# A change to a kernel

A Trainium2 kernel in raw Bass. Each change is traced through the code before it is run; then its result is given, and at the end why.

## The inputs

From the reference program:

~~~python
D_MODEL = 1024
BATCH = 1
SEQ = 512
DEPTH = 2
CHUNK = 64
N_MIXERS = 2
RWKV_HEAD = 64
RWKV_HEADS = D_MODEL // RWKV_HEAD
DECAY_LORA = 64
AAA_LORA = 64
MV_LORA = 32
GATE_LORA = 160
GN_EPS = 64e-5
CONV_WIDTH = 31
FFN_CONV_WIDTH = 3
D_FF = 2816
MEM_TOKENS = 256
XATTN_HEADS = 4
XATTN_HEAD_DIM = D_MODEL // XATTN_HEADS
NORM_EPS = 1e-6
LN_EPS = 1e-5
DEPTH_2 = 1
Q_BLOCK = 128
GLA_HEADS = 4
GLA_DK = 64
GLA_DV = 128
GLA_LOWRANK = 16
GLA_TAU = 16.0
FOX_HEADS = 8
FOX_HD = 64
CONV_W = 3
EPS = 1e-6
GLA_WIDTH = GLA_HEADS * GLA_DV
FOX_WIDTH = FOX_HEADS * FOX_HD
IN_SPLITS = (GLA_HEADS * GLA_DK, GLA_HEADS * GLA_DK, GLA_WIDTH, GLA_WIDTH, GLA_LOWRANK,
             FOX_WIDTH, FOX_WIDTH, FOX_WIDTH, FOX_HEADS, D_MODEL, D_MODEL)
IN_COLS = sum(IN_SPLITS)
IN_OFFSETS = tuple(int(v) for v in np.cumsum(IN_SPLITS)[:-1])
_drawn_inputs = setup_inputs
def setup_inputs(seed=0):
    out = dict(first_inputs(seed))
    for name, value in second_inputs(seed + 1).items():
        if name != "x":
            out[name + "_2"] = value
    return out
def setup_inputs(seed=0):
    import zlib
    import numpy as np
    out = dict(_drawn_inputs(seed))
    spreads = {}
    factors = {'mem_norm_g': 4.211,
     'norm_xattn_g': 6.365,
     'rwkv_w1': 2.908,
     'rwkv_w2': 2.832,
     'rwkv_ln_b': 3.326,
     'conv_b_in': 4.234,
     'conv_ln_b': 4.352,
     'conv_b_out': 2.736,
     'norm_mix_g_2': 3.566,
     'gla_alpha_b_2': 3.462,
     'gla_out_norm_g_2': 8.0,
     'fox_q_norm_g_2': 8.0,
     'fox_k_norm_g_2': 8.0,
     'gate_b_2': 3.801,
     'norm_ffn_g_2': 12.033,
     'conv_b_2': 16.646,
     'norm_final_g_2': 7.821}
    for name, (base, spread) in spreads.items():
        noise = np.random.default_rng([zlib.crc32(name.encode()), seed]).standard_normal(out[name].shape)
        drawn = base * np.exp(spread * noise) if base else spread * noise
        out[name] = __import__('jax').numpy.asarray(drawn.astype(out[name].dtype))
    for name, factor in factors.items():
        out[name] = (out[name] * factor).astype(out[name].dtype)
    return out
~~~

## The kernel

This version passes the check below. Parts that the changes do not touch are left out, as marked.

~~~python
from contextlib import ExitStack
import numpy as np
import concourse.bass as bass
from concourse import mybir
F32 = mybir.dt.float32
F32R = mybir.dt.float32r
ALU = mybir.AluOpType
ACT = mybir.ActivationFunctionType
AX = mybir.AxisListType
P = 128
D = 1024
KT = D // P
T = 512
MEM = 256
FF = 2816
FT = FF // P
BLOCKS = 8
SLOTS = 4
CH = 64
NCH = T // CH
CONVW = 31
HALF = 256
PETAPS = 7
ODD = 2
# ... lines 25 to 60 left out
NPAR = _c
def constants():
    i = np.arange(P)
    s, t = i[:, None], i[None, :]
    same64 = (s // 64) == (t // 64)
    f = lambda m: m.astype(np.float32)
    common = np.concatenate([f(s == t), np.ones((P, P), np.float32), f(same64)], 1)
    tt = np.arange(64)[None, :]
    ss = s % 64
    core = [(ss // 16 == tt // 16) & (ss < tt),
            (ss // 16 == tt // 16) & (tt < ss),
            (ss // 32 == tt // 32) & (ss // 16 != tt // 16) & (tt < ss),
            (ss // 32 != tt // 32) & (tt < ss),
            ss < tt, ss <= tt, ss == tt]
    scan = np.broadcast_to(f(np.arange(T) % CH != 0)[None, :], (P, T))
    prep = np.zeros((P, 4, 8), np.float32)
# ... lines 77 to 86 left out
    negsel = np.zeros((P, 8, P), np.float32)
    for h in range(8):
        negsel[32 + h, h, :] = -1
    return {
        "c_common": common,
        "c_prep": prep.reshape(P, -1),
        "c_core": np.concatenate([f(m) for m in core], 1),
        "c_post": np.concatenate([bsel.reshape(P, -1), centre], 1),
        "c_hybrid": np.concatenate([scan, gla, fox, negsel.reshape(P, -1)], 1),
    }
CONST_COLS = {"c_common": 3 * P, "c_prep": 4 * 8, "c_core": 7 * CH, "c_post": 5 * P,
              "c_hybrid": T + 2 * P + 8 * P}
class Chain:
    def __init__(self, eng, sem):
        self.eng, self.sem, self.base, self.n, self.at = eng, sem, 0, 0, None
    def step(self, ins):
        ins.then_inc(self.sem, 1)
        self.n += 1
    def wait(self, back=0):
        v = self.base + self.n - back
        self.eng.wait_ge(self.sem, v if self.at is None else self.at + v)
    def enter(self, i, stride):
        self.base, self.n, self.at = self.base + self.n, 0, i * stride
    def leave(self, rounds, stride):
        assert self.n == stride, (self.n, stride)
        self.base, self.n, self.at = self.base + stride * rounds, 0, None
class Placed:
    def __init__(self, first, count, others):
        self.first, self.count, self.others = first, count, others
    def __getitem__(self, key):
        return (self.first if key[1] < self.count else self.others)[key]
class Plan:
    def __init__(self):
        self.total, self.first = {}, {}
    def take(self, stage, **counts):
        for what, n in counts.items():
            self.first[stage, what] = self.total.get(what, 0)
            self.total[what] = self.first[stage, what] + n
    def norm(self, stage, split=True):
        n = KT if split else 0
        self.take(stage, sq=KT, rstd=1, split=n, val=n)
    def __call__(self, stage, what):
        return self.first[stage, what]
def build_program(nc, dram):
    plan = Plan()
# ... lines 132 to 136 left out
    for stage, n in (("ka", 3), ("lora_w", 1), ("kb", 2), ("lora_a", 1), ("kc", 3), ("gate_in", 2), ("w2a2", 16),
                     ("r", 8), ("v", 8), ("g2", 8), ("o", 8)):
        plan.take(stage, tile=n)
# ... lines 140 to 149 left out
            plan.take("cin", tile=16)
# ... lines 151 to 168 left out
    plan.take("fox_norm", sq=8)
    plan.take("gla", sq=4, split=4)
    plan.take("fox", split=4)
    plan.take("branch", tile=16, full=8, split=KT, val=KT)
    plan.take("out2", tile=8, x=KT)
    plan.norm("norm_ffn2")
    plan.take("norm_ffn2", total=1)
# ... lines 176 to 181 stand in the diff
        def size(shape):
            return 4 * int(np.prod(shape[1:]))
        def at(name, shape, dtype, offset):
            assert offset + size(shape) <= nc.sbuf_usable_end, (name, offset)
            return nc.alloc_sbuf_tensor_at(name, shape, dtype, offset=offset)
        def place(name, shape, dtype=F32):
            t = at(name, shape, dtype, cursor[0])
            cursor[0] += (size(shape) + 31) // 32 * 32
            return t
        def sem(name):
            return ctx.enter_context(nc.semaphore(name))
# ... lines 193 to 195 left out
        xt_at = cursor[0]
        xt = place("xt", [P, KT, T + 1])
        act_at = cursor[0]
        act_odd = place("act_odd", [P, KT, T], F32R)
        cursor[0] += 16384 + 256
        uph, upl = (at("up" + n, [P, KT, T], F32R, act_at + 160 + 16384 * j) for j, n in enumerate("hl"))
# ... lines 202 to 213 stand in the diff
        ident, ones, blk64 = (common[:, j * P:(j + 1) * P] for j in range(3))
        b_eps, b_ln, b_gn, b_rn, b_q, b_eps2 = (eps[:, j:j + 1] for j in range(6))
        MU = {"r": 0, "w": 1, "k": 2, "v": 3, "a": 4, "g": 5}
        def x(k):
            return xt[:, k, 1:T + 1]
        def pc(name, k=0):
            c = k + PCOL[name]
            return par[:, c:c + 1] if isinstance(c, int) else par[:, bass.ds(c, 1)]
        cursor[0] = zone
        seqs = place("seqs", [P, 5, 16, 4, CH])
# ... lines 224 to 249 left out
        c_core = place("c_core", [P, 7, CH])
# ... lines 251 to 254 left out
        c_post = at("c_post", [P, 5, P], F32, yx_at)
# ... lines 256 to 258 left out
        cursor[0] = zone
# ... lines 260 to 264 left out
        cursor[0] = zone + 32768
# ... lines 266 to 271 left out
        cursor[0] = yx_at + 2048
        meml = place("meml", [P, KT, MEM], F32R)
        meml_end = cursor[0]
        headh = Placed(at("head_odd", [P, KT, T], F32R, meml_end + 352), ODD,
                       at("headh", [P, KT, T], F32R, meml_end + 512))
        headl = at("headl", [P, KT, T], F32R, zone + 32768)
        cursor[0] = zone
# ... lines 279 to 285 stand in the diff
        cursor[0] = zone + 49152
        ub = place("ub", [P, KT, T])
        glu = place("glu", [P, KT, T])
        cursor[0] = meml_end
        gp = place("gp", [P, KT, T + CONVW - 1])
        diag = [place("diag1", [P, PETAPS, P])]
        cursor[0] = zone + 24576
# ... lines 293 to 295 left out
        cursor[0] = zone
# ... lines 297 to 328 left out
        bank = [psum[:, i, :] for i in range(8)]
# ... lines 330 to 346 left out
        omu_ready, h_ready, part_ready = sem("omu_ready"), sem("h_ready"), sem("part_ready")
        sq_ready, sq_used = sem("sq_ready"), sem("sq_used")
# ... lines 349 to 355 stand in the diff
        bsel_in, kss_ready, rn_ready, bsel_mm, kk_ready = (
            sem(n) for n in ("bsel_in", "kss_ready", "rn_ready", "bsel_mm", "kk_ready"))
# ... lines 358 to 386 left out
        SC = 2
        def numbered(names, per=1, first=()):
# ... lines 389 to 463 left out
        def _(pe):
            pe.sem_inc(units_used, UC)
            pe.sem_inc(sq_used, SC)
            pe.sem_inc(bonus_mm, SC)
# ... lines 468 to 482 left out
            def part(stage, k):
                pe.wait_ge(lo_ready, plan(stage, "split") + k + 1 + SC)
            def dense(stage, source, hi, lo, n=T, units=None, skip=0, also=None):
                u0, t0 = UNIT0[stage] + skip, plan(stage, "tile") + skip
                with pe.Fori(0, (units or dict(STREAM)[stage]) // SLOTS) as i:
                    for s in range(SLOTS):
                        split_unit(i * SLOTS + (u0 + s))
                        free_bank(i * SLOTS + (t0 + s))
                        for k in range(KT):
                            if s == 0:
                                part(source, k)
                            mm = product(bank[(t0 + s) % 4][:, 0:n], (u0 + s) % SLOTS, k,
                                         hi[:, k, 0:n], lo[:, k, 0:n], k == 0, k == KT - 1, rest=rest_at(hi, k))
                        mm.then_inc(units_used, 1)
                        if also:
                            also(i, s)
            def apart(t):
                pe.transpose(bank[t % 4][:, 0:P], ident, ident)
            def tile(stage, j, source, hi, lo, n=T, behind_plain=False):
                u, t = UNIT0[stage] + j, plan(stage, "tile") + j
                split_unit(u)
                free_bank(t)
                if behind_plain:
                    apart(t)
                for k in range(KT):
                    part(source, k)
# ... lines 509 to 514 stand in the diff
            def down(stage, source, hi, lo):
                u0, t0 = UNIT0[stage], plan(stage, "tile")
                with pe.Fori(0, 2) as i:
                    for s in range(4):
                        free_bank(i * 4 + (t0 + s))
                        for k in range(FT):
# ... lines 521 to 525 left out
                            mm = product(bank[(t0 + s) % 4][:, :], (u0 + j) % SLOTS, k % BLOCKS,
                                         hi[:, k, :], lo[:, k, :], k == 0, k == FT - 1)
                            if k % BLOCKS == BLOCKS - 1 or k == FT - 1:
                                mm.then_inc(units_used, 1)
            def norm_sum(stage, n=T):
                for k in range(KT):
                    pe.wait_ge(sq_ready, plan(stage, "sq") + k + 1)
                    pe.matmul(bank[4][:, 0:n], ones, sq[:, k % 2, 0:n], start=(k == 0),
                              stop=(k == KT - 1)).then_inc(sq_used, 1)
            pe.wait_ge(common_in, 16)
            norm_total("norm0")
            for b in (1, 2):
                pe.matmul(bank[b][:, 0:3 * P], ones, common[:, :], start=True, stop=True)
                pe.matmul(bank[b][:, 3 * P:T], ones, ident, start=True, stop=True)
            def mixed(stage, j, name):
                tile(stage, j, "mix" + name, mixh[MIX_TO[name]], mixl[MIX_TO[name]])
            for j in range(3):
                mixed("ka", j, "k")
            pe.wait_ge(h_ready, KT)
            mixed("lora_w", 0, "w")
# ... lines 546 to 563 left out
            def knorm_sum(j):
                pe.wait_ge(sq_ready, plan("knorm", "sq") + j + 1)
                pe.matmul(psum[0:8, 4 + j // 4, :], selk[:, j % 4, :], key_square(j), start=(j % 4 == 0),
                          stop=(j % 4 == 3)).then_inc(sq_used, 1)
# ... lines 568 to 804 left out
            def variance(k):
# ... lines 806 to 808 left out
                pe.matmul(bank[6 + k % 2], blk64, sq[:, k % 2, :], start=True, stop=True).then_inc(var_pe, 1)
# ... lines 810 to 843 left out
            def values_by_token(l):
                for mt in range(2):
                    for c in range(2):
                        for j in range(4):
                            ins = pe.transpose(bank[4 + 2 * mt + c][:, j * P:(j + 1) * P],
                                               vals[:, 4 * c + j, mt * P:(mt + 1) * P], ident)
# ... lines 850 to 856 stand in the diff
                values_by_token(0)
            def attention(l):
# ... lines 859 to 869 left out
                if l == 0:
# ... lines 871 to 874 left out
                    for j in range(4, 8):
                        tile("q0", j, "norm_x0", acth, actl)
                        if j == 5:
# ... lines 878 to 886 stand in the diff
                    scores(0)
                    for j in range(5, 8):
                        tile("q1", j, "norm_x1", headh, headl)
# ... lines 890 to 915 left out
                tile(f"xo{l}", 0, f"heads{l}", headh, headl, behind_plain=True)
                for j in range(1, KT):
                    tile(f"xo{l}", j, f"heads{l}", headh, headl)
# ... lines 919 to 931 stand in the diff
                def taps(k):
                    pe.wait_ge(diag_ready, k - 1)
# ... lines 934 to 940 left out
                def mean(k0, k1):
                    for k in range(k0, k1):
                        pe.wait_ge(u_ready, max(k + 1, 6))
# ... lines 944 to 951 stand in the diff
                    taps(k)
                    for j in (4 + 2 * k, 5 + 2 * k):
                        tile("cin", j, "norm_conv", acth, actl)
# ... lines 955 to 965 left out
            def hybrid():
# ... lines 967 to 970 left out
                pe.matmul(bank[5][:, :], ones, acc_y[:, :], start=True, stop=True).then_inc(sum_mm, 1)
# ... lines 972 to 1184 left out
        def _(act):
            act.sem_inc(evacuated, UC)
            chain = Chain(act, act_chain)
            def hold():
                act.sem_inc(act_held, 1)
# ... lines 1190 to 1216 left out
            def x_is_ready(stage):
                return lambda k: act.wait_ge(x_ready, k + (plan(stage, "x") + 1 + SC))
# ... lines 1219 to 1225 left out
            def mix_high(name, k0, k1):
                to = mixh[MIX_TO[name]]
                for k in range(k0, k1):
                    m = MIXES.index(name) * KT + k
                    act.wait_ge(val_ready, plan("mixk", "val") + m + 1)
                    act.activation(to[:, k, :], mixed_value(m), ACT.Identity).then_inc(hi_ready, 1)
                    if m + 2 < len(MIXES) * KT:
                        mix_part(m + 2)
            def high_part(stage, to, n=T, count=KT):
                g0, v0 = plan(stage, "split"), plan(stage, "val")
                with act.Fori(0, count // 2) as i:
                    for s in range(2):
                        act.wait_ge(val_ready, i * 2 + (v0 + s + 1))
                        hold()
                        act.activation(to[:, i * 2 + s, 0:n], tmp[:, (g0 + s) % 2, 0:n],
                                       ACT.Identity).then_inc(hi_ready, 1)
# ... lines 1242 to 1256 left out
            def deltas(stage, skip=0, count=8):
                x0 = plan(stage, "x") + skip
                with act.Fori(0, count // 4) as i:
                    for s in range(4):
# ... lines 1261 to 1267 stand in the diff
                def half(i):
                    for s in range(4):
                        for j in range(per - 1):
                            weight_high(UNIT0[stage] + s * per + j + SLOTS, i, 4 * per)
                        act.wait_ge(x_ready, i * 4 + (x0 + s + 1 + SC))
                        act.sem_inc(evacuated, 1)
                        act.wait_ge(val_ready, i * 4 + (v0 + s + 1))
                        hold()
                        act.activation(h[:, i * 4 + s, :], tmp[:, (g0 + s) % 2, :], ACT.Identity).then_inc(hi_ready, 1)
                        for j in range(n):
                            act.wait_ge(sq_used, i * (4 * n) + (sq0 + n * s + j + 1))
# ... lines 1279 to 1289 stand in the diff
                    half(1)
# ... lines 1291 to 1296 stand in the diff
                    for u in range(u0 + 3 * m + SLOTS, u0 + 3 * m + 2 + SLOTS):
                        if u < UNITS:
# ... lines 1299 to 1301 left out
                    act.wait_ge(sq_used, sq0 + m + 1)
# ... lines 1303 to 1305 left out
                for h in range(2):
# ... lines 1307 to 1309 left out
                    act.wait_ge(sq_used, sq0 + KT - 2 + SC)
                    act.activation(sq[:, 1, n], x(KT - 1)[:, n], ACT.Square).then_inc(sq_ready, 1)
                    act.wait_ge(sum_mm, plan("last", "total") + h + 1)
# ... lines 1313 to 1316 left out
            def total_rms(norm, n=T, to=rstd):
                act.wait_ge(sum_mm, plan(norm, "total") + 1)
# ... lines 1319 to 1321 left out
            for k in range(KT):
                act.wait_ge(x_in[k // 2], 16)
                act.wait_ge(sq_used, plan("norm0", "sq") + k + 1)
                act.activation(sq[:, k % 2, :], x(k), ACT.Square).then_inc(sq_ready, 1)
            act.activation(tmp[:, 0, 0:1], b_eps, ACT.Ln)
            act.wait_ge(sum_mm, plan("norm0", "total") + 1)
# ... lines 1328 to 1341 left out
            act.dma_start(selk[:, :, :], dram["c_prep"].rearrange("p (k h) -> p k h", k=4)).then_inc(selk_in, 16)
# ... lines 1343 to 1491 left out
            def post_high(k):
                act.wait_ge(val_ready, v0 + k + 1)
                act.activation(acth[:, k, :], tmp[:, (g0 + k) % 2, :], ACT.Identity).then_inc(hi_ready, 1)
# ... lines 1495 to 1516 left out
            def squares(norm, k, source):
                act.wait_ge(sq_used, plan(norm, "sq") + k + 1)
                act.activation(sq[:, k % 2, 0:source.shape[1]], source, ACT.Square).then_inc(sq_ready, 1)
            def added_o(j):
                act.wait_ge(x_ready, plan("o", "x") + j + 1 + SC)
# ... lines 1522 to 1531 left out
            for k in range(4):
                if k == 1:
                    added_o(3)
                squares("norm_x0", k, x(k))
# ... lines 1536 to 1541 stand in the diff
                    for s in range(4):
                        act.wait_ge(units_used, i * 4 + (u0 + s + 1 + UC))
                        hold()
                        act.activation(to(i * 4 + skip + s), bank_of(t0 + s)[:, 0:n], func).then_inc(evacuated, 1)
# ... lines 1546 to 1553 left out
            def memory_side():
# ... lines 1555 to 1563 left out
                for j in range(4, 16):
                    kv_tile(j)
                    if j < 12:
                        act.wait_ge(val_ready, v0 + j - 3)
                        act.activation(acth[:, j - 4, :], stream_value(j - 4), ACT.Identity).then_inc(hi_ready, 1)
                    if j == 4:
                        act.wait_ge(lo_ready, plan("norm_mem0", "split") + KT + SC)
# ... lines 1571 to 1573 left out
            def attention(l):
                def exps(h):
                    act.wait_ge(smax_ready, 4 * l + h + 1)
                    for tt in range(4):
                        ins = act.activation(prob[:, h % 2, tt, :],
                                             bank[4 + tt // 2][:, (tt % 2) * MEM:(tt % 2 + 1) * MEM], ACT.Exp,
                                             bias=snegm[:, h, tt:tt + 1], scale=1.0 / 16,
# ... lines 1581 to 1594 left out
                for h in range(4):
# ... lines 1596 to 1599 left out
                    for j in range(2 * h, 2 * h + 2):
                        t = plan(f"heads{l}", "tile") + j
                        act.wait_ge(tile_full, plan(f"heads{l}", "full") + j + 1)
                        act.wait_ge(lo_ready, g0 + j + 1)
# ... lines 1604 to 1610 stand in the diff
                g0, v0 = plan(up, "split"), plan(up, "val")
                per = 2 if l < 2 else 1
                with act.Fori(0, FT // 2) as i:
                    for s in range(4):
                        weight_high(UNIT0[up] + s + SLOTS, i)
                    for s in range(2):
                        act.wait_ge(conv_ready, i * (2 * per) + (c0 + per * s + 1 + UC))
                        act.activation(sg[:, s, :], cg[:, s, :],
                                       ACT.Silu if l < 2 else ACT.Gelu_apprx_tanh).then_inc(gate_ready, 1)
                    for s in range(2):
                        act.wait_ge(val_ready, i * 2 + (v0 + s + 1))
                        hold()
                        act.activation(hidh[:, i * 2 + s, :], tmp[:, (g0 + s) % 2, :],
                                       ACT.Identity).then_inc(hi_ready, 1)
# ... lines 1625 to 1630 left out
            def convolution():
                act.wait_ge(x_ready, plan("down0", "x") + KT + SC)
# ... lines 1633 to 1636 left out
                def sigmoid(k):
                    act.wait_ge(evacuated, plan("cin", "tile") + 2 * k + 2 + UC)
                    act.activation(glu[:, k, :], glu[:, k, :], ACT.Sigmoid,
                                   bias=pc("conv_b_in", k + KT)).then_inc(sig_ready, 1)
# ... lines 1641 to 1650 left out
                def convolved(k):
                    act.wait_ge(tap_ready, k + 1)
                    act.activation(ub[:, k, :], bank[4 + k % 4], ACT.Identity, bias=pc("conv_dw_b", k)).then_inc(u_ready, 1)
# ... lines 1654 to 1718 left out
            def hybrid():
# ... lines 1720 to 1823 left out
                def fox_exps(h):
# ... lines 1825 to 1827 left out
                    for qt in range(4):
# ... lines 1829 to 1832 left out
                        ins = act.activation(fp[:, h % 2, FOX_OFF[qt]:FOX_OFF[qt] + n], bank[b][:, o:o + n], ACT.Exp,
                                             bias=fneg[:, h, qt:qt + 1], accum_out=fsum[:, h, qt:qt + 1])
# ... lines 1835 to 1838 left out
                for h in range(4):
                    act.activation(acth[:, h, :], gr[:, h, :], ACT.Identity).then_inc(hi_ready, 1)
                fox_exps(1)
                g0 = plan("fox", "split")
                for h in range(8):
# ... lines 1844 to 1855 left out
                    act.wait_ge(lo_ready, g0 + p + 1)
                    act.activation(tmp[r, (g0 + p) % 2, :], bank[3 + 4 * (h % 2)][r, :],
                                   ACT.Identity).then_inc(fo_a, 1)
                    if h % 2:
                        act.wait_ge(fo_a, h + 1)
                        act.activation(acth[:, 4 + p, :], tmp[:, (g0 + p) % 2, :], ACT.Identity).then_inc(hi_ready, 1)
                g0, v0 = plan("branch", "split"), plan("branch", "val")
                for k in range(KT):
                    act.wait_ge(val_ready, v0 + k + 1)
                    act.activation(yh[:, k, :], tmp[:, (g0 + k) % 2, :], ACT.Identity).then_inc(hi_ready, 1)
# ... lines 1866 to 1872 stand in the diff
                    act.dma_start(dram["out"][:, k:k + 2, HALF:T], xt[:, k:k + 2, HALF + 1:T + 1]).then_inc(out_in, 16)
                act.wait_ge(out_in, 16 * KT)
# ... lines 1875 to 1882 left out
            last_norm()
        @block.vector
        def _(dve):
            dve.sem_inc(x_ready, SC)
            dve.sem_inc(lo_ready, SC)
            dve.sem_inc(prep_done, 1)
            dve.sem_inc(conv_ready, UC)
            chain = Chain(dve, dve_chain)
            mul, add, sub = ALU.mult, ALU.add, ALU.subtract
            def bank_of(t):
                return bank[t % 4]
            def lows(stage, h, l, i, n=T):
                g = plan(stage, "split")
                for s in range(2):
                    dve.wait_ge(hi_ready, i * 2 + (g + s + 1))
                    dve.tensor_tensor(l[:, i * 2 + s, 0:n], tmp[:, (g + s) % 2, 0:n],
                                      h[:, i * 2 + s, 0:n].bitcast(F32), sub).then_inc(lo_ready, 1)
            def normed(stage, source, gain, h=None, l=None, n=T):
                dve.wait_ge(rstd_ready, plan(stage, "rstd") + 1)
                with dve.Fori(0, KT // 2) as i:
                    for s in range(2):
                        dve.wait_ge(lo_ready, i * 2 + (plan(stage, "split") + s + 1))
                        dve.scalar_tensor_tensor(
                            out=tmp[:, (plan(stage, "split") + s) % 2, 0:n], in0=source(i * 2 + s),
                            scalar=gain(i * 2 + s), in1=rstd[:, 0:n], op0=mul, op1=mul).then_inc(val_ready, 1)
                    lows(stage, h or acth, l or actl, i, n)
            def added(stage, per, skip, i, s, bias=None):
                xk = xt[:, i * 4 + (skip + s), 1:T + 1]
                dve.wait_ge(units_used, i * (4 * per) + (UNIT0[stage] + (skip + s + 1) * per + UC))
                b = bank_of(plan(stage, "tile") + skip + s)
                if bias:
                    ins = dve.scalar_tensor_tensor(out=xk, in0=b, scalar=pc(bias, i * 4 + s), in1=xk, op0=add, op1=add)
                else:
                    ins = dve.tensor_tensor(xk, xk, b, add)
                ins.then_inc(x_ready, 1)
            def residual(stage, skip=0, count=KT):
# ... lines 1919 to 1925 stand in the diff
                chain.wait()
                def half(i):
                    for s in range(4):
                        k = i * 4 + s
                        xk, t_ = xt[:, k, 1:T + 1], tmp[:, (g0 + s) % 2, :]
                        added(stage, per, 0, i, s, bias)
                        dve.wait_ge(x_ready, i * 4 + (x0 + s + 1 + SC))
                        dve.wait_ge(lo_ready, i * 4 + (g0 + s + 1))
                        dve.tensor_scalar(t_, xk, pc(gain[0], k + col), pc(gain[1], k) if n == 2 else None,
                                          mul, mul if n == 2 else ALU.bypass).then_inc(val_ready, 1)
                        dve.wait_ge(hi_ready, i * 4 + (g0 + s + 1))
                        dve.tensor_tensor(l[:, k, :], t_, h[:, k, :].bitcast(F32), sub).then_inc(lo_ready, 1)
                        for j, b in enumerate(acc):
# ... lines 1939 to 1953 stand in the diff
                chain.wait()
                for m in range(KT - 1):
                    added("down2", 3, m, 0, 0)
                    dve.wait_ge(sq_ready, sq0 + m + 1)
                    dve.wait_ge(sq_used, sq0 + m + SC)
                    dve.tensor_tensor(rstd[:, :], rstd[:, :], sq[:, m % 2, :], add).then_inc(sq_used, 1)
                for h in range(2):
# ... lines 1961 to 1963 left out
                    dve.tensor_tensor(xk, xk, bank_of(t0 + KT - 1 + h)[:, 0:HALF], add).then_inc(x_ready, 1)
# ... lines 1965 to 1974 left out
            for k in range(KT):
                dve.wait_ge(sq_ready, plan("norm0", "sq") + k + 1)
                dve.wait_ge(sq_used, plan("norm0", "sq") + k + SC)
                dve.tensor_tensor(rstd[:, :], rstd[:, :], sq[:, k % 2, :], add).then_inc(sq_used, 1)
# ... lines 1979 to 1986 left out
            def mix_value(m):
                name, k = MIXES[m // KT], m % KT
                dve.wait_ge(part_ready, m + 1)
                dve.wait_ge(lo_ready, plan("mixk", "split") + m + 1)
                dve.scalar_tensor_tensor(out=mixed_value(m), in0=xt[:, k, 0:T], scalar=pc("mu", k + MU[name] * KT),
                                         in1=mixed_part(m), op0=mul, op1=add).then_inc(val_ready, 1)
            def mix_low(m):
                to, k = MIX_TO[MIXES[m // KT]], m % KT
                dve.wait_ge(hi_ready, plan("mixk", "split") + m + 1)
                dve.tensor_tensor(mixl[to][:, k, :], mixed_value(m), mixh[to][:, k, :].bitcast(F32),
                                  sub).then_inc(lo_ready, 1)
# ... lines 1998 to 2177 left out
            def post_value(n):
# ... lines 2179 to 2189 left out
                dve.wait_ge(lo_ready, g0 + n + 1)
# ... lines 2191 to 2193 left out
            def post_low(k):
                dve.wait_ge(hi_ready, g0 + k + 1)
                dve.sem_inc(evacuated, 1)
                dve.tensor_tensor(actl[:, k, :], tmp[:, (g0 + k) % 2, :], acth[:, k, :].bitcast(F32), sub).then_inc(lo_ready, 1)
# ... lines 2198 to 2205 left out
            def squares_added(norm, k, n=T):
                dve.wait_ge(sq_ready, plan(norm, "sq") + k + 1)
                dve.wait_ge(sq_used, plan(norm, "sq") + k + SC)
                dve.tensor_tensor(rstd[:, 0:n], rstd[:, 0:n], sq[:, k % 2, 0:n], add).then_inc(sq_used, 1)
# ... lines 2210 to 2219 left out
            chain.wait()
            for k in range(4):
                squares_added("norm_x0", k)
# ... lines 2223 to 2228 stand in the diff
                    def stream_low(k):
                        dve.wait_ge(hi_ready, s0 + k + 1)
                        dve.tensor_tensor(actl[:, k, :], stream_value(k), acth[:, k, :].bitcast(F32), sub).then_inc(lo_ready, 1)
                    dve.wait_ge(rstd_ready, plan("norm_x0", "rstd") + 1)
                    for k in range(KT):
                        dve.wait_ge(lo_ready, s0 + k + 1)
# ... lines 2235 to 2239 left out
                else:
                    dve.wait_ge(rstd_ready, plan("norm_x1", "rstd") + 1)
                def queries(j0, j1):
                    for j in range(j0, j1):
                        dve.wait_ge(units_used, UNIT0["q1"] + j + 1 + UC)
                        dve.tensor_tensor(query[:, j, :], bank_of(plan("q1", "tile") + j), rstd[:, :],
                                          mul).then_inc(evacuated, 1)
# ... lines 2247 to 2252 left out
                def head_lows(h):
                    for j in range(2 * h, 2 * h + 2):
                        dve.wait_ge(hi_ready, g0 + j + 1)
                        dve.tensor_tensor(headl[:, j, :], tmp[:, (g0 + j) % 2, :], headh[:, j, :].bitcast(F32),
                                          sub).then_inc(lo_ready, 1)
# ... lines 2258 to 2276 left out
                for h in range(4):
# ... lines 2278 to 2281 left out
                    if h < 2:
                        soft_max(h + 2)
# ... lines 2284 to 2290 stand in the diff
                t0, u0, c0 = plan(f"up{l}", "tile"), UNIT0[f"up{l}"], plan(f"up{l}", "conv")
                g0, v0 = plan(f"up{l}", "split"), plan(f"up{l}", "val")
                dve.wait_ge(rstd_ready, plan(f"norm_ffn{l}", "rstd") + 1)
# ... lines 2294 to 2303 left out
                with dve.Fori(0, FT // 2) as i:
                    chain.enter(i, 8)
                    for s in range(4):
                        col = (i * 2 + s // 2) * 3 + ((s % 2) * FT * 3 + l * 2 * FT * 3)
# ... lines 2308 to 2311 left out
                    for s in range(4):
                        col = (i * 2 + s // 2) * 3 + ((s % 2) * FT * 3 + l * 2 * FT * 3)
# ... lines 2314 to 2317 left out
                    for s in range(4):
                        col = (i * 2 + s // 2) * 3 + ((s % 2) * FT * 3 + l * 2 * FT * 3)
# ... lines 2320 to 2323 left out
                    for s in range(2):
                        dve.wait_ge(gate_ready, i * 2 + (c0 // 2 + s + 1))
                        dve.wait_ge(conv_ready, i * 4 + (c0 + 2 * s + 2 + UC))
                        dve.wait_ge(lo_ready, i * 2 + (g0 + s + 1))
# ... lines 2328 to 2330 left out
                if l == 1:
                    residual_normed("down1", 3, "norm_h", ["final_norm_g", "norm_mix_g_2"], [acc_x, acc_y])
                    dve.wait_ge(sq_used, plan("norm_h", "sq") + 2 * KT + SC)
# ... lines 2334 to 2337 left out
            def convolution():
                chain.step(dve.memset(gp[:, :, 0:CONVW - 1], 0.0))
                chain.wait()
                t0 = plan("cin", "tile")
# ... lines 2342 to 2357 left out
                def tap(k, j, back):
                    acc = bank[4 + k % 4]
# ... lines 2360 to 2454 left out
            def hybrid():
# ... lines 2456 to 2544 left out
                def fox_max(h):
                    for q0, q1 in ((0, 3), (3, 4)):
# ... lines 2547 to 2552 left out
                        dve.tensor_scalar(fneg[:, h, q0:q1], fmax[:, h, q0:q1], -1.0, None, mul).then_inc(fmax_ready, 1)
                def fox_lows(p):
                    dve.wait_ge(hi_ready, g0 + p + 1)
                    dve.tensor_tensor(actl[:, 4 + p, :], tmp[:, (g0 + p) % 2, :], acth[:, 4 + p, :].bitcast(F32),
                                      sub).then_inc(lo_ready, 1)
# ... lines 2558 to 2569 left out
                for h in range(4):
                    dve.wait_ge(hi_ready, plan("gla", "split") + h + 1)
                    dve.wait_ge(gla_done, h + 1)
                    dve.tensor_tensor(actl[:, h, :], gr[:, h, :], acth[:, h, :].bitcast(F32), sub).then_inc(lo_ready, 1)
# ... lines 2574 to 2587 left out
                with dve.Fori(0, KT // 2) as i:
                    for s in range(2):
# ... lines 2590 to 2593 left out
                        dve.wait_ge(units_used, i * 2 + (u0 + s + 1 + UC))
                        dve.tensor_tensor(gb, gb, bank_of(t0 + 2 * s + 1), mul).then_inc(evacuated, 1)
                        dve.wait_ge(evacuated, i * 4 + (t0 + 2 * s + 2 + UC))
# ... lines 2597 to 2603 stand in the diff
                    chain.enter(i, 4)
                    for s in range(2):
                        j = i * 2 + s
# ... lines 2607 to 2621 left out
                    for s in range(2):
                        dve.wait_ge(evacuated, i * 4 + (t0 + 2 * s + 2 + UC))
                        dve.wait_ge(gate_ready, i * 2 + (2 * FT + s + 1))
                        dve.wait_ge(lo_ready, i * 2 + (g0 + s + 1))
# ... lines 2626 to 2728 left out
~~~

## The check

Each version is built for the chip and then run in the instruction-level simulator with its race detector on. The run must end, and the outputs must be finite and agree with the reference within bounds. A version can fail by a data race, a semaphore race, a deadlock, NaN or inf, wrong values, a read of memory that it has not written, or a refusal by the build. The simulator fills memory that was never written with NaN and refuses most reads of bytes that still belong to an earlier tile.

## Change 1, to the kernel above

~~~diff
--- before.py
+++ after.py
@@ -176,6 +176,8 @@
     plan.take("up2", tile=2 * FT, split=FT, val=FT, conv=FT)
     plan.take("down2", tile=8, x=KT)
     plan.take("last", sq=KT + 1, rstd=2, total=2)
+    for stage in ("norm_x0", "norm_ffn0", "norm_conv", "norm_x1", "norm_ffn1", "norm_ffn2"):
+        plan.take(stage, sums=1)
     ctx = ExitStack()
     with ctx:
         cursor = [2048]
@@ -202,12 +204,15 @@
         acth, actl = Placed(act_odd, ODD, uph), upl
         par = place("par", [P, NPAR + 6])
         eps = par[:, NPAR:NPAR + 6]
+        common_at = cursor[0]
         common = place("common", [P, 3 * P])
+        ones_r = at("ones_r", [P, P], F32R, common_at + 4 * P)
         omu = at("omu", [P, 7 * KT], F32, 229120)
         tmp_at = cursor[0]
         tmp = place("tmp", [P, 2, T])
         sq_at = cursor[0]
         sq = place("sq", [P, 2, T])
+        sums = at("sums", [P, 2, T], F32R, sq_at)
         rstd_at = cursor[0]
         rstd = place("rstd", [P, T])
         zone = cursor[0]
@@ -279,7 +284,6 @@
         hidh, hidl = place("hidh", [P, FT, T], F32R), place("hidl", [P, FT, T], F32R)
         cu_at = cursor[0]
         cu = place("cu", [P, 4, T + 2])
-        firsth, firstl = (at("first" + n, [P, KT, T], F32R, zone + 49504 + 16384 * j) for j, n in enumerate("hl"))
         assert act_at % 512 == 32 and zone % 512 == 192
         cg, cv, sg = (place("ffn_" + n, [P, 2, T]) for n in ("cg", "cv", "sg"))
         acc_y, acc_x = (at("acc_" + n, [P, T], F32, cu_at + 8256 + 2048 * j) for j, n in enumerate("yx"))
@@ -349,7 +353,7 @@
         rstd_ready = sem("rstd_ready")
         val_ready, hi_ready, lo_ready = sem("val_ready"), sem("hi_ready"), sem("lo_ready")
         mid_split = sem("mid_split")
-        first_hi, first_lo = sem("first_hi"), sem("first_lo")
+        sum_hi, sum_lo = sem("sum_hi"), sem("sum_lo")
         x_ready = sem("x_ready")
         sum_mm, acc_ready = sem("sum_mm"), sem("acc_ready")
         dve_chain, act_chain = sem("dve_chain"), sem("act_chain")
@@ -509,6 +513,13 @@
                     ins = product(bank[t % 4][:, 0:n], u % SLOTS, k, hi[:, k, 0:n], lo[:, k, 0:n],
                                   k == 0, k == KT - 1, rest=rest_at(hi, k))
                 ins.then_inc(units_used, 1)
+            def split_total(stage):
+                pe.wait_ge(sum_lo, plan(stage, "sums") + 1)
+                for j in range(2):
+                    for c in range(0, T, HALF):
+                        ins = pe.matmul(bank[4][:, c:c + HALF], ones_r[:, :], sums[:, j, c:c + HALF],
+                                        start=j == 0 and c == 0, stop=j == 1 and c + HALF == T)
+                ins.then_inc(sum_mm, 1)
             def norm_total(stage, n=T):
                 pe.wait_ge(sq_used, plan(stage, "sq") + KT + SC)
                 pe.matmul(bank[4][:, 0:n], ones, rstd[:, 0:n], start=True, stop=True).then_inc(sum_mm, 1)
@@ -850,7 +861,7 @@
                         ins.then_inc(vt_mm, 1)
             def memory_side():
                 dense("kv0", "norm_mem0", memh, meml, n=MEM, units=4)
-                norm_total("norm_x0")
+                split_total("norm_x0")
                 dense("kv0", "norm_mem0", memh, meml, n=MEM, units=12, skip=4)
                 pe.wait_ge(lo_ready, plan("norm_x0", "split") + KT + SC)
                 pe.wait_ge(evacuated, plan("kv0", "tile") + 16 + UC)
@@ -878,9 +889,9 @@
                             second_scores()
                 else:
                     tile("q1", 0, "norm_x1", headh, headl)
+                    tile("q1", 1, "norm_x1", headh, headl)
                     pe.wait_ge(vt_ready, 8)
-                    norm_total("norm_x1")
-                    tile("q1", 1, "norm_x1", headh, headl, behind_plain=True)
+                    split_total("norm_x1")
                     for j in range(2, 5):
                         tile("q1", j, "norm_x1", headh, headl)
                     pe.wait_ge(evacuated, plan("q1", "tile") + 2 + UC)
@@ -919,13 +930,11 @@
             def ffn(l):
                 up, norm = f"up{l}", f"norm_ffn{l}"
                 tile(up, 0, norm, uph, upl)
-                norm_total(norm)
-                pe.wait_ge(first_hi, KT * (l + 1))
-                pe.wait_ge(first_lo, KT * (l + 1))
-                tile(up, 1, norm, firsth, firstl, behind_plain=True)
-                tile(up, 2, norm, firsth, firstl)
-                dense(up, norm, uph, upl, units=2 * FT - 4, skip=3)
-                tile(up, 2 * FT - 1, norm, uph, upl)
+                tile(up, 1, norm, uph, upl)
+                split_total(norm)
+                dense(up, norm, uph, upl, units=2 * FT - 4, skip=2)
+                for j in range(2 * FT - 2, 2 * FT):
+                    tile(up, j, norm, uph, upl)
                 if l < 2:
                     down(f"down{l}", up, hidh, hidl)
             def convolution():
@@ -944,8 +953,8 @@
                         ins = pe.matmul(bank[5][:, :], ones, ub[:, k, :], start=(k == 0), stop=(k == KT - 1))
                     return ins
                 tile("cin", 0, "norm_conv", acth, actl)
-                norm_total("norm_conv")
-                tile("cin", 1, "norm_conv", acth, actl, behind_plain=True)
+                tile("cin", 1, "norm_conv", acth, actl)
+                split_total("norm_conv")
                 for j in range(2, 8):
                     tile("cin", j, "norm_conv", acth, actl)
                 for k in range(2, 6):
@@ -1261,7 +1270,10 @@
                         act.wait_ge(x_ready, i * 4 + (x0 + s + 1 + SC))
                         act.sem_inc(evacuated, 1)
                         weight_high(UNIT0[stage] + skip + s + SLOTS, i)
-            def deltas_normed(stage, per, norm, gain=None, h=acth, again=None):
+            def sum_high(stage):
+                act.wait_ge(sq_used, plan(stage, "sq") + KT + SC)
+                act.activation(sums[:, 0, :], rstd[:, :], ACT.Identity).then_inc(sum_hi, 1)
+            def deltas_normed(stage, per, norm, gain=None, h=acth):
                 x0, sq0 = plan(stage, "x"), plan(norm, "sq")
                 g0, v0 = plan(norm, "split"), plan(norm, "val")
                 n = 2 if gain else 1
@@ -1279,11 +1291,6 @@
                             hold()
                             act.activation(sq[:, (n * s + j) % 2, :], x(i * 4 + s), ACT.Square,
                                            scale=pc(gain, i * 4 + s) if j else 1.0).then_inc(sq_ready, 1)
-                        if again:
-                            act.wait_ge(hi_ready, i * 4 + (g0 + s + 1))
-                            hold()
-                            act.activation(again[:, i * 4 + s, :], h[:, i * 4 + s, :].bitcast(F32),
-                                           ACT.Identity).then_inc(first_hi, 1)
                         weight_high(UNIT0[stage] + (s + 1) * per - 1 + SLOTS, i, 4 * per)
                 if isinstance(h, Placed):
                     half(0)
@@ -1291,6 +1298,8 @@
                 else:
                     with act.Fori(0, 2) as i:
                         half(i)
+                if not gain:
+                    sum_high(norm)
             def last_deltas():
                 u0, x0, sq0 = UNIT0["down2"], plan("down2", "x") + SC, plan("last", "sq")
                 for m in range(KT - 1):
@@ -1536,6 +1545,7 @@
             for k in range(4, KT):
                 added_o(k)
                 squares("norm_x0", k, x(k))
+            sum_high("norm_x0")
             def evac(stage, to, func=ACT.Identity, n=T, count=None, skip=0, bias=None):
                 u0, t0 = UNIT0[stage] + skip, plan(stage, "tile") + skip
                 with act.Fori(0, (count or dict(STREAM)[stage]) // 4) as i:
@@ -1604,7 +1614,7 @@
                         act.activation(tmp[:, (g0 + j) % 2, :], bank_of(t), ACT.Identity).then_inc(evacuated, 1)
                         act.wait_ge(evacuated, t + 1 + UC)
                         act.activation(headh[:, j, :], tmp[:, (g0 + j) % 2, :], ACT.Identity).then_inc(hi_ready, 1)
-                deltas_normed(f"xo{l}", 1, f"norm_ffn{l}", h=uph, again=firsth)
+                deltas_normed(f"xo{l}", 1, f"norm_ffn{l}", h=uph)
             def ffn(l):
                 total_rms(f"norm_ffn{l}")
                 up, c0 = f"up{l}", plan(f"up{l}", "conv")
@@ -1866,7 +1876,7 @@
                     weight_high(UNIT0["branch"] + k + SLOTS)
                     if k < 5:
                         sigmoids(2 * k + 6, 2 * k + 8)
-                deltas_normed("out2", 1, "norm_ffn2", h=uph, again=firsth)
+                deltas_normed("out2", 1, "norm_ffn2", h=uph)
             def last_norm():
                 for k in (0, 4):
                     act.wait_ge(x_ready, plan("down2", "x") + SC + 2 * KT + 1 + k + 2)
@@ -1919,7 +1929,10 @@
                 with dve.Fori(0, count // 4) as i:
                     for s in range(4):
                         added(stage, 1, skip, i, s)
-            def residual_normed(stage, per, norm, gain, acc, col=0, h=acth, l=actl, bias=None, again=None):
+            def sum_low(stage):
+                dve.wait_ge(sum_hi, plan(stage, "sums") + 1)
+                dve.tensor_tensor(sums[:, 1, :], rstd[:, :], sums[:, 0, :].bitcast(F32), sub).then_inc(sum_lo, 1)
+            def residual_normed(stage, per, norm, gain, acc, col=0, h=acth, l=actl, bias=None):
                 x0, sq0, g0, n = plan(stage, "x"), plan(norm, "sq"), plan(norm, "split"), len(acc)
                 for b in acc:
                     chain.step(dve.memset(b[:, :], 0.0))
@@ -1939,15 +1952,14 @@
                             dve.wait_ge(sq_ready, i * (4 * n) + (sq0 + n * s + j + 1))
                             dve.wait_ge(sq_used, i * (4 * n) + (sq0 + n * (s - 1) + j + 1 + SC))
                             dve.tensor_tensor(b[:, :], b[:, :], sq[:, (n * s + j) % 2, :], add).then_inc(sq_used, 1)
-                        if again:
-                            dve.wait_ge(lo_ready, i * 4 + (g0 + s + 1 + SC))
-                            dve.tensor_copy(again[:, k, :], l[:, k, :].bitcast(F32)).then_inc(first_lo, 1)
                 if isinstance(h, Placed):
                     half(0)
                     half(1)
                 else:
                     with dve.Fori(0, 2) as i:
                         half(i)
+                if n == 1:
+                    sum_low(norm)
             def residual_last():
                 x0, sq0, t0 = plan("down2", "x"), plan("last", "sq"), plan("down2", "tile")
                 chain.step(dve.memset(rstd[:, :], 0.0))
@@ -2223,6 +2235,7 @@
             for k in range(4, KT):
                 added("o", 1, k, 0, 0)
                 squares_added("norm_x0", k)
+            sum_low("norm_x0")
             def attention(l):
                 if l == 0:
                     s0 = plan("norm_x0", "split")
@@ -2284,7 +2297,7 @@
                     if h:
                         head_lows(h - 1)
                 head_lows(3)
-                residual_normed(f"xo{l}", 1, f"norm_ffn{l}", ["norm_ffn_g"], [rstd], l * KT, uph, upl, again=firstl)
+                residual_normed(f"xo{l}", 1, f"norm_ffn{l}", ["norm_ffn_g"], [rstd], l * KT, uph, upl)
             def ffn(l):
                 dve.memset(cu[:, :, 0:2], 0.0).then_inc(pad_ready, 1)
                 dve.wait_ge(pad_ready, l + 1)
@@ -2597,7 +2610,7 @@
                         dve.wait_ge(lo_ready, i * 2 + (g0 + s + 1))
                         dve.tensor_tensor(tmp[:, (g0 + s) % 2, :], ga, gb, add).then_inc(val_ready, 1)
                     lows("branch", yh, yl, i)
-                residual_normed("out2", 1, "norm_ffn2", ["norm_ffn_g_2"], [rstd], 0, uph, upl, again=firstl)
+                residual_normed("out2", 1, "norm_ffn2", ["norm_ffn_g_2"], [rstd], 0, uph, upl)
             def ffn2(scaled):
                 t0, v0, g0 = plan("up2", "tile"), plan("up2", "val"), plan("up2", "split")
                 with dve.Fori(0, FT // 2) as i:
~~~

### Trace

**Step 1. The hunks.**
1. `plan.take(stage, sums=1)` for six norms: new counter `sums`.
2. `ones_r` (F32R, [P, P]) placed at `common_at + 4 * P`; `sums` (F32R, [P, 2, T]) placed at `sq_at`.
3. `firsth`, `firstl` removed.
4. Semaphores `first_hi`, `first_lo` become `sum_hi`, `sum_lo`.
5. New `split_total`: four float32r matmuls into `bank[4]`; waits `sum_lo`, increments `sum_mm`.
6. `memory_side`: `split_total("norm_x0")`.
7. q1: tile 1 moves before the total and loses `behind_plain`.
8. `ffn`: same move, `dense` with `skip=2`, two closing tiles.
9. cin: same move.
10. ScalarE: `sum_high` writes `sums[:, 0, :]` from `rstd`; the `again` copies go; calls added.
11. VectorE: `sum_low` writes `sums[:, 1, :]`; the `again` copies go; calls added.

**Step 2. Counts of `sum_hi` and `sum_lo`.** The plan gives norm_x0 0, norm_ffn0 1, norm_conv 2, norm_x1 3, norm_ffn1 4, norm_ffn2 5, so the waits are 1 to 6. Neither semaphore gets a starting increment. `sum_high` runs under `if not gain`, `sum_low` under `if n == 1`. The norm_h call has two accumulators and skips it. The printed calls cover norm_x0 and the three ffn norms. The calls for norm_conv and norm_x1 are left out. Each `sum_low` waits for its own `sum_hi` value, and each `split_total` for its own `sum_lo` value. No printed line breaks the count.

**Step 3. Overwrite of `sq` by `sums`.** Do the writes hit a slot still being read? `sum_high` waits `sq_used >= plan(stage, "sq") + KT + SC`, the value `norm_total` waits for. In `squares_added`, trip k increments `sq_used` from `sq0 + k + SC` to `sq0 + k + 1 + SC`; the last trip, k = 7, reaches `sq0 + 10`. Every read of both `sq` slots is finished and `rstd` is final. `sum_low` starts after `sum_hi`, which follows that wait, so its read of `rstd` behind the last VectorE add is ordered as well. Both halves of `sums` are written under that name before TensorE reads them.

**Step 4. Next writers of `sq` and `rstd`.** TensorE reads `sums` until `sum_mm` fires. ScalarE's `total_rms` waits `sum_mm >= plan(norm, "total") + 1` and comes before the next norm's `Square` on that queue; in `ffn` it is the first line. Its write of `rstd` follows `sum_mm`, hence `sum_lo`, hence both reads of `rstd`. For the ffn norms that wait closes both hazards. The place of `total_rms` for norm_x0, norm_conv and norm_x1 is in lines left out.

**Step 5. Accumulation flags in `bank[4]`.** The four matmuls run as (j, c):
- (0, 0): columns 0 to 255, `start` true. The Trainium skill, PSUM — Partial Sum Buffer, states that such a matmul clears the written-bits of the whole bank on the quadrants it writes, here all four.
- (0, 256): no `start`, bits clear, so it overwrites columns 256 to 511.
- (1, 0): bits set, adds the low part.
- (1, 256): adds, with `stop`.

The same page warns that a second `start` in the bank would clear the first group's bits; `start=j == 0 and c == 0` holds once only. The column ranges are disjoint. The Trainium skill, TensorE: Matmul & The Clock Gate, states that matmuls end in program order, so the increment on the last one covers all four. The sum is ones times (high + low), the old total.

**Step 6. Earlier readers of `bank[4]`.** `norm_total` wrote it behind `sq_used >= sq0 + KT + SC`. `split_total` writes it behind `sum_lo`, which implies that value through `sum_hi`. In the q1 branch `pe.wait_ge(vt_ready, 8)` still stands in front. The total moves later on the queue, never earlier.

**Step 7. Moving tile 1 ahead of the total: a cycle?** Tile 1 waits in `split_unit`, `free_bank` and `part`. `part(source, k)` waits for the same `lo_ready` values as tile 0. `free_bank(t0 + 1)` is left out; the bank `(t0 + 1) % 4` was last used by tile `t0 - 3`, in the previous stage, whose evacuation is counted in `deltas_normed` before any `rstd_ready` of this norm. That function also runs `weight_high(... + SLOTS)`, four units ahead. With banks 0 to 3 holding tiles t0 to t0 + 3, nothing needs `rstd` before tile t0 + 4, which is issued after `split_total`. No cycle appears.

**Step 8. Unit counts in `ffn`.** FT = 22, so 44 units. Tiles 0 and 1; `dense` with 40 units, 10 trips, `skip=2`: trip 0 covers 2 to 5, trip 4 covers 18 to 21, trip 9 covers 38 to 41; tiles 42 and 43 close. Slot `(u0 + s) % SLOTS` and bank `(t0 + s) % 4` are constant over trips because the stride is 4. Every unit is done once.

**Step 9. Removed blocks.** The ScalarE copy takes with it a `hi_ready` wait and one `hold()`; the VectorE copy a `lo_ready` wait; TensorE two waits. The removed `lo_ready` wait covered reads of `l`, which TensorE still guards in `part`. Reuse of `tmp` keeps its own `lo_ready` wait. Any waiter on `act_held` is left out. Without `apart(t)`, tile 1 follows tile 0, as tiles without `behind_plain` follow each other; `split_total` now has float32r operands. What `apart` protects the Trainium skill does not say.

**Step 10. Who writes `ones_r`?** `common_at + 4 * P` is byte 512, float32 column 128 of `common`; 128 columns end at 255. That is the `ones` block of `c_common`. Alignment to 4 bytes holds. `ones_r` is a separate tensor made by `alloc_sbuf_tensor_at`, not a bitcast view of `common`. The name occurs twice in the diff: at its allocation and as the stationary operand in `split_total`. It is new, so no omitted line can name it. The bytes are filled under the name `common`, behind `common_in`, and stay in use under it as `ones`. Compare `sums`, which `sum_high` and `sum_low` write under its own name, and `uph`, written as `h` by ScalarE. The first matmul of `split_total("norm_x0")` therefore reads 512 bytes per partition through a tensor that no instruction has written, bytes that belong to `common`. The check refuses most reads of bytes that still belong to an earlier tile. This happens on every schedule.

**Step 11. Operand legality.** The Trainium skill, DMA: Bandwidth & Descriptors, states that a float32r destination always counts as a cast. The constant arrives as float32, with no casting producer for `ones_r`. Whether the build refuses such an operand the Trainium skill does not say. The ScalarE and VectorE writes into `sums` are 4-byte SBUF writes with inputs starting at partition 0.

**Step 12. Weighing.** Steps 2 to 9 show no race, cycle or wrong sum in the printed lines. Step 10 gives a fault that is independent of timing, met at the first `split_total`, after four kv0 units. A build refusal from step 11 would come earlier but is only possible. The forecast is a refused read of `ones_r`, never written under that name.

Verdict before the run: it reads memory that it has not written, or goes out of bounds (chance of passing: 30 in 100).

### Result

The version read memory that it had not written, or went out of bounds.

~~~text
RuntimeError: Attempt to read data for sbuf tensor ones_r_58 (id: 15) accessed memory that's potentially conflicting with
  - common_57 (line 188, 
~~~

## Trying a fix

Step 10 found it: the message, cut after line 188 (the allocation inside `at`), names `ones_r_58` (id 15) against `common_57`. The repair needs a ones block written under its own name. `rstd`'s bytes are free between `sum_low` and `sum_mm`, so no space is added.

~~~diff
--- before.py
+++ after.py
@@ -205,7 +205,5 @@
         par = place("par", [P, NPAR + 6])
         eps = par[:, NPAR:NPAR + 6]
-        common_at = cursor[0]
         common = place("common", [P, 3 * P])
-        ones_r = at("ones_r", [P, P], F32R, common_at + 4 * P)
         omu = at("omu", [P, 7 * KT], F32, 229120)
         tmp_at = cursor[0]
@@ -216,4 +214,5 @@
         rstd_at = cursor[0]
         rstd = place("rstd", [P, T])
+        ones_r = at("ones_r", [P, P], F32R, rstd_at)
         zone = cursor[0]
         ident, ones, blk64 = (common[:, j * P:(j + 1) * P] for j in range(3))
@@ -515,5 +514,5 @@
                 ins.then_inc(units_used, 1)
             def split_total(stage):
-                pe.wait_ge(sum_lo, plan(stage, "sums") + 1)
+                pe.wait_ge(sum_lo, 2 * plan(stage, "sums") + 2)
                 for j in range(2):
                     for c in range(0, T, HALF):
@@ -1933,4 +1932,6 @@
                 dve.wait_ge(sum_hi, plan(stage, "sums") + 1)
                 dve.tensor_tensor(sums[:, 1, :], rstd[:, :], sums[:, 0, :].bitcast(F32), sub).then_inc(sum_lo, 1)
+                dve.wait_ge(sum_lo, 2 * plan(stage, "sums") + 1)
+                dve.tensor_copy(ones_r[:, :], ones).then_inc(sum_lo, 1)
             def residual_normed(stage, per, norm, gain, acc, col=0, h=acth, l=actl, bias=None):
                 x0, sq0, g0, n = plan(stage, "x"), plan(norm, "sq"), plan(norm, "split"), len(acc)
~~~

VectorE now writes `ones_r` as F32R after both reads of `rstd`, and TensorE waits for that copy. The `sum_lo` waits become 2 to 12 in steps of two. `total_rms` rewrites `rstd` only after `sum_mm`. The remaining risk is a left-out line that touches `rstd` or `sq` inside that window, or a second fault that the refusal hid in the moved tiles; the printed lines show neither, so a pass is more likely than not. Chance of passing: 66 in 100.

The patched version passed the check.

The run confirms that a written `ones_r` removes the refusal and that no second fault shows in the simulator; it was not run on a chip. The patch cures the fault that the check reported; by the code TensorE reads the same values of 1.0 as in the refused version. In `split_total` TensorE no longer reads the constant where it was loaded: each of the six norms copies `ones` again, between the low part and the total, with one more VectorE wait. That `rstd`'s bytes are free there rests for norm_x0, norm_conv and norm_x1 partly on left-out lines.

## Why change 1 failed

The deciding rule is the check's: most reads are refused while the bytes belong to another tensor, whatever values they hold. Before the change `ones` was a slice of `common`, so TensorE read the constant under the name that the load had written.

By the code only the checker objects: the aliased bytes hold float32 1.0 behind `pe.wait_ge(common_in, 16)`, the bits that a fill of ones also writes (not run on a chip).

The trace in hindsight. Step 10 decided it, and the forecast of step 12 followed it. The result settles the doubt of step 11: the failing version reached the simulator, so the build accepted the float32r operand without a casting producer. Steps 2, 4, 7 and 9 rested partly on left-out lines (the norm_conv and norm_x1 calls, the place of `total_rms`, `free_bank`, waiters on `act_held`); step 11 took the float32 load of `common` from unprinted lines. The patched version keeps the order that those steps examined, apart from the added copy and the `sum_lo` values, and the simulator found no race or cycle there.

To carry over. When a change places a new tensor by address over another tensor's bytes in order to read them, under the same dtype or another, find the instruction that writes those bytes under the new name before the first read. If there is none, the check refuses most such reads, even if the bytes hold the right values.
